# A change to a kernel

A Trainium2 kernel in raw Bass. Each change is traced through the code before it is run; then its result is given, and at the end why.

## The inputs

From the reference program:

~~~python
D_MODEL = 1024
BATCH = 1
SEQ = 256
DEPTH = 1
CHUNK = 64
Q_BLOCK = 128
HEAD_DIM = 64
N_HEADS_SB = 8
N_HEADS_FOX = 8
D_SB = N_HEADS_SB * HEAD_DIM
D_FOX = N_HEADS_FOX * HEAD_DIM
N_BRANCH = 2
IN_SIZES = (D_SB, D_SB, D_SB, D_SB,
            D_FOX, D_FOX, D_FOX, D_FOX,
            N_HEADS_FOX,
            N_BRANCH * D_MODEL)
D_IN = sum(IN_SIZES)
EPS = 1e-6
NEG_BIG = -1e30
D_MIX = D_MODEL
D_ATTN = D_MIX // 2
D_CONV = D_MIX - D_ATTN
N_HEADS = D_ATTN // HEAD_DIM
N_KV = 2
HPG = N_HEADS // N_KV
KV_DIM = N_KV * HEAD_DIM
N_MIX_GROUPS = D_MIX // HEAD_DIM
CONV_WIDTH = 3
CMP_LEN = 32
CMP_STRIDE = 16
CMP_HIDDEN = 256
SLC_LEN = 64
N_SELECT = 16
WINDOW = 512
N_BUCKETS = 32
MAX_DISTANCE = 128
N_GROUPS = 8
EXPERTS_PER_GROUP = 8
N_EXPERTS = N_GROUPS * EXPERTS_PER_GROUP
TOP_K = 2
D_EXPERT = D_MODEL // 2
MOE_BLOCK = 128
FORCED_SCORE = 1e4
N_IN = D_ATTN + 6 * KV_DIM + 3 * N_HEADS + 3 * D_CONV
_drawn_inputs = setup_inputs
def setup_inputs(seed=0):
    out = dict(first_inputs(seed))
    for name, value in second_inputs(seed + 1).items():
        if name != "x":
            out[name + "_2"] = value
    return out
def setup_inputs(seed=0):
    import zlib
    import numpy as np
    out = dict(_drawn_inputs(seed))
    spreads = {}
    factors = {'b_ada': 2.997,
     'norm_g': 5.418,
     'b_gate': 8.0,
     'b_ada_2': 3.965,
     'norm1_w_2': 5.784,
     'q_norm_w_2': 8.0,
     'k_norm_w_2': 8.0,
     'cmp_pos_k_2': 8.0,
     'cmp_pos_v_2': 3.098,
     'out_norm_w_2': 7.397,
     'norm2_w_2': 7.453,
     'b_group_2': 8.0,
     'b_expert_2': 8.0}
    for name, (base, spread) in spreads.items():
        noise = np.random.default_rng([zlib.crc32(name.encode()), seed]).standard_normal(out[name].shape)
        drawn = base * np.exp(spread * noise) if base else spread * noise
        out[name] = jnp.asarray(drawn.astype(out[name].dtype))
    for name, factor in factors.items():
        out[name] = (out[name] * factor).astype(out[name].dtype)
    return out
~~~

## The kernel

This version passes the check below. Parts that the changes do not touch are left out, as marked.

~~~python
from contextlib import ExitStack
import numpy as np
import concourse.bass as bass
from concourse import mybir
ALU = mybir.AluOpType
ACT = mybir.ActivationFunctionType
F32 = mybir.dt.float32
I32 = mybir.dt.int32
AX = mybir.AxisListType.X
P = 128
T = 256
TI = T // P
D = 1024
DC = D // P
HD = 64
H = 8
W5 = 512
EPS = 1e-6
NEG = -1e30
QSCALE = HD ** -0.5
NCMP = (T - 32) // 16 + 1
NE = 64
SLOTS = 32
ITEMS = 4
MAIN = NE // ITEMS
ROUNDS = MAIN + 2 * T // SLOTS // ITEMS
# ... lines 27 to 30 left out
PAIRS, ALL_PAIRS = MAIN // 2, ROUNDS // 2
C_ID, C_INV, C_GE, C_LE, C_LT, C_ONE, C_GT, C_IOTA, C_S1, C_S1C, C_S2, C_S2C = [k * P for k in range(12)]
C_NM = 12 * P
C_NS = C_NM + 256
C_D64 = C_NS + P
C_D8 = C_D64 + 64
C_THR = C_D8 + 8
# ... lines 38 to 58 left out
def build(nc, t, out):
    with ExitStack() as ctx:
        def sb(name, cols, dt=F32, parts=P):
            return ctx.enter_context(nc.sbuf_tensor(name, [parts, cols], dt))
        def sem(name):
# ... lines 64 to 69 stand in the diff
        x = sb("x_sb", TI * D)
        flex = sb("flex", 4096)
        hT, zS, PT = flex[:, 0:DC * T], flex[:, 2048:2816], flex[:, 2816:3584]
        hoT = sb("hoT", BM, parts=33)
        xn = sb("xn", TI * D)
# ... lines 75 to 79 left out
        U = sb("U", 2 * 384)
# ... lines 81 to 86 left out
        ab = sb("ab", 6 * DC)
        stat = sb("stat", 4 * 72)
        soft = sb("soft", 3 * 32)
        ssum = sb("ssum", 24)
        cm = sb("cm", 32)
        wf = sb("wf", DC * 8)
# ... lines 93 to 98 stand in the diff
        rbx = sb("rbx", 8)
        rt = sb("rt", 64)
        rGQ = sb("rGQ", 128)
        ids = sb("ids", 96, I32)
        def cc(o, n=P, parts=P):
            return cst[0:parts, o:o + n]
        IDN = cc(C_ID)
# ... lines 106 to 121 left out
        X = ar(9344, 1024)
# ... lines 123 to 145 left out
        sel, wsel, wc = (U[:, k * 256:(k + 1) * 256] for k in range(3))
        rL = Pb[:, 0:144]
# ... lines 148 to 153 stand in the diff
            return ring[:, s * 4096:(s + 1) * 4096]
        def mslot(q):
# ... lines 156 to 177 left out
        unit_done = [sem("unit_done0"), sem("unit_done1")]
        unit_free = [sem("unit_free0"), sem("unit_free1")]
        (misc_done, misc_free, mod_ok, mod2_sum, tr_done, tr_free, e_sig) = [
            sem(n) for n in ("misc_done", "misc_free", "mod_ok", "mod2_sum", "tr_done", "tr_free", "e_sig")]
        (st_z, st_zc, st_ln, st_L, st_Lm, st_c, st_w, st_pv) = [
            sem(n) for n in ("st_z", "st_zc", "st_ln", "st_L", "st_Lm", "st_c", "st_w", "st_pv")]
        (fx_u, fx_z, fx_m, fx_p, fx_sc, fx_pv) = [
            sem(n) for n in ("fx_u", "fx_z", "fx_m", "fx_p", "fx_sc", "fx_pv")]
        names = ("f_e f_l f_lf ya_ok mg_ok x_ok sq_ok qk_ok cp_T cp_X cp_h cp_e cp_H cp_w2 cp_v cp_k cp_z cp_s "
# ... lines 187 to 194 stand in the diff
        dve_ch, act_ch = sem("dve_chain"), sem("act_chain")
        def colchunk(w, c0, n=W5):
# ... lines 197 to 219 left out
        WO2 = len(chunks)
        chunks += [colchunk(t["w_out_2"][0], n * W5) for n in range(2)]
        NCH = len(chunks)
# ... lines 223 to 226 left out
        def cview(n):
            a, b = chunks[n][1]
            return ringv(n)[:, 0:a * b].rearrange("p (a b) -> p a b", a=a)
        def unit_read(u):
            return unit_done[u % 2], u // 2 + 1
        read_by = [(mod_raw, n + 1) for n in range(4)]
# ... lines 233 to 247 left out
        hT3 = hT[:].rearrange("p (c t) -> p c t", c=DC)
        x3 = x[:].rearrange("p (i d) -> p i d", i=TI)
        xn3 = xn[:].rearrange("p (i d) -> p i d", i=TI)
# ... lines 251 to 269 left out
        xe3 = xe.rearrange("p (c n) -> p c n", c=DC)
        actT3 = actT.rearrange("p (j n) -> p j n", j=4)
        sel3 = sel.rearrange("p (i n) -> p i n", i=TI)
        wsel3 = wsel.rearrange("p (i n) -> p i n", i=TI)
# ... lines 274 to 276 left out
        MS, VA, RS, TM = (stat[:, k * 72:(k + 1) * 72] for k in range(4))
        SM, MX, CO = (soft[:, k * 32:(k + 1) * 32] for k in range(3))
        NRM = [(2, P), (2, P), (2, P), (12, P), (12, P), (2, 16), (16, P), (16, P), (1, P), (1, P)]
        NO = [sum(w for w, _ in NRM[:k]) for k in range(len(NRM) + 1)]
        JA, JB = PT[:, 0:W5], Pb[:, 0:W5]
        block = ctx.enter_context(nc.Block())
        @block.sync
        def _(sp):
            sp.dma_start(cst[:, 0:2 * P], t["constants"][:, 0:2 * P]).then_inc(ld_id, 16)
            for n in range(NCH):
                if n == 1:
                    sp.dma_start(x3, t["x"][0].rearrange("(i p) d -> p i d", p=P)).then_inc(ld_x, 16)
                if n >= RING:
                    sp.wait_ge(*read_by[n - RING])
                sp.dma_start(cview(n), chunks[n][0]).then_inc(ring_in[n % RING], 16)
            w1, w3, w2 = t["w1_2"][0], t["w3_2"][0], t["w2_2"][0]
            def load(half, g, e, expert):
                slots, _ = group_of(half, g)
                q = slots[e]
                w = (w1, w3, w2)[g][bass.ds(expert, 1)] if not isinstance(expert, int) else (w1, w3, w2)[g][expert:expert + 1]
                src = w.rearrange("o (p r) n -> p (o r n)", p=P)
# ... lines 298 to 304 stand in the diff
                        sp.wait_ge(sem_, value)
# ... lines 306 to 328 left out
        def _(pe):
# ... lines 330 to 335 left out
            def unit_bank():
                u = units[0]
                if u >= 2:
                    pe.wait_ge(unit_free[u % 2], u // 2)
                units[0] += 1
                return u % 2
# ... lines 342 to 356 left out
            def to_features(src3, i, k):
                pe.wait_ge(xn_done, k)
                for c in range(DC):
                    mm = pe.transpose(ps[:, (2, 5)[i] + c // 4, (c % 4) * P:(c % 4 + 1) * P],
                                      src3[:, i, c * P:(c + 1) * P], IDN)
                mm.then_inc(xt_done, 1)
# ... lines 363 to 386 left out
            def token_unit(lhs3, i, rhs, kc_, n=W5):
                b = unit_bank()
                for c in range(kc_):
                    mm = pe.matmul(ps[:, b, 0:n], lhs3[:, c, i * P:(i + 1) * P], rhs[:, c, :],
                                   start=c == 0, stop=c == kc_ - 1)
                mm.then_inc(unit_done[b], 1)
# ... lines 393 to 706 left out
            for half, bank in ((1, 2), (0, 5)):
                for i in range(TI):
                    pe.wait_ge(xn_done, 7 + 2 * (1 - half) + i)
                    for c in range(4):
# ... lines 711 to 769 stand in the diff
                                           skip_group_check=True)
                    mm.then_inc(mring_free, 1)
                pe.wait_ge(m_a, it + 1)
                pe.wait_ge(m_wc, it + 1)
# ... lines 774 to 779 stand in the diff
                    pe.wait_ge(mring_in[q], landed(k, fill))
                for j in range(4):
                    for n in range(2):
                        for e in range(ITEMS):
                            o = j * D + n * W5
                            mm = pe.matmul(ps[32 * e:32 * e + 32, 2 + n, :], actT3[:, j, 32 * e:32 * e + 32],
                                           mslot(slots[e])[:, o:o + W5], start=j == 0, stop=j == 3,
                                           skip_group_check=True)
                mm.then_inc(mring_free, 1)
                pe.wait_ge(m_ye, it + 1)
                for c in range(4):
                    i, n = c // 2, c % 2
                    mm = pe.matmul(ps[:, (7, 6, 4, 5)[c], :], wc3[:, i, :], ye[:, n * W5:(n + 1) * W5],
# ... lines 793 to 799 stand in the diff
            with pe.If(n_over > 0):
                with pe.Fori(PAIRS, ALL_PAIRS) as k:
                    for half in range(2):
                        round_(k, half)
        @block.scalar
        def _(act):
            n_ch = [0]
            def link(ins):
                n_ch[0] += 1
                ins.then_inc(act_ch, 1)
                act.wait_ge(act_ch, n_ch[0])
# ... lines 811 to 814 left out
            def squares(out_, src, width, acc_):
                act.activation(out_, src, ACT.Square, scale=width ** -0.5, accum_out=acc_).then_inc(ms_done, 1)
                n_ms[0] += 1
            def to_hT(a, i, k, bank=(2, 5)):
                act.wait_ge(xt_done, k)
                for c in range(4):
                    dst, src = hT3[:, c, i * P:(i + 1) * P], ps[:, bank[i], c * P:(c + 1) * P]
                    if a is None:
                        ins = act.copy(dst, src)
                    elif a[1] is None:
                        ins = act.activation(dst, src, ACT.Copy, scale=a[0][:, c:c + 1])
                    else:
                        ins = act.activation(dst, src, ACT.Identity, scale=a[0][:, c:c + 1], bias=a[1][:, c:c + 1])
                ins.then_inc(hta_done, 1)
# ... lines 829 to 974 left out
            for w in range(10):
# ... lines 976 to 1009 left out
                if w == 7:
                    act.wait_ge(tr_done, trs[0] + 1)
                    act.copy(PcT, ps[:, 4, :]).then_inc(tr_free, 1)
                    trs[0] += 1
            for i in range(TI):
                act.wait_ge(att_ok, i + 1)
                act.activation(hT[:, D + i * W5:D + (i + 1) * W5], xn3[:, i, W5:D], ACT.Square,
                               scale=HD ** -0.5).then_inc(sq_ok, 1)
            act.wait_ge(cp_p, 1)
            for i in range(TI):
                act.activation(hT[:, i * W5:(i + 1) * W5], ps[:, 5 + i, :], ACT.Square,
# ... lines 1021 to 1051 stand in the diff
                    round_(it)
        @block.vector
        def _(dve):
            n_ch = [0]
            def link(ins):
                n_ch[0] += 1
                ins.then_inc(dve_ch, 1)
                dve.wait_ge(dve_ch, n_ch[0])
            def bc(ap, n):
                return bass.AP(tensor=ap.tensor, offset=ap.offset, ap=list(ap.ap) + [[0, n]])
# ... lines 1062 to 1075 left out
            def to_hT(a, i, k, bank=(3, 6)):
                dve.wait_ge(xt_done, k)
                for c in range(4, DC):
                    dst, src = hT3[:, c, i * P:(i + 1) * P], ps[:, bank[i], (c - 4) * P:(c - 3) * P]
                    if a is None:
                        ins = dve.tensor_copy(dst, src)
                    elif a[1] is None:
                        ins = dve.tensor_scalar(dst, src, a[0][:, c:c + 1], None, ALU.mult)
                    else:
                        ins = dve.tensor_scalar(dst, src, a[0][:, c:c + 1], a[1][:, c:c + 1], ALU.mult, ALU.add)
                ins.then_inc(htv_done, 1)
# ... lines 1087 to 1166 left out
            for u in range(26):
# ... lines 1168 to 1221 left out
                if u == 23:
# ... lines 1223 to 1226 left out
                    for i in range(TI):
# ... lines 1228 to 1230 left out
                        dve.tensor_tensor(s8, s8, bc(CO[:, i:16:2], HD), ALU.mult).then_inc(ya_ok, 1)
# ... lines 1232 to 1234 left out
                if 1 <= u <= 2 * MODQ:
                    mod2_part((u - 1) // 2, (u - 1) % 2)
# ... lines 1237 to 1242 stand in the diff
                    for n in range(2):
                        u = 24 + 4 * b + 2 * i + n
# ... lines 1245 to 1273 left out
            def residual(u, o, i, n, done):
                unit_wait(u)
                dve.tensor_tensor(tmp, grow[:, o + n * W5:o + (n + 1) * W5], ps[:, u % 2, :],
                                  ALU.mult).then_inc(unit_free[u % 2], 1)
                dve.wait_ge(unit_free[u % 2], u // 2 + 1)
                xs = x3[:, i, n * W5:(n + 1) * W5]
                ins = dve.tensor_tensor(xs, xs, tmp, ALU.add)
                if done:
                    ins.then_inc(x_ok, 1)
                else:
                    link(ins)
# ... lines 1285 to 1397 left out
            for half in (1, 0):
                dve.wait_ge(sq_ok, 4 if half else 6)
# ... lines 1400 to 1403 left out
                for i in range(TI):
                    dst = xn3[:, i, half * W5:(half + 1) * W5].rearrange("p (h d) -> p h d", d=HD)
                    src = dst if half else ps[:, 5 + i, :].rearrange("p (h d) -> p h d", d=HD)
# ... lines 1407 to 1493 stand in the diff
                for i in range(TI):
                    ins = dve.scalar_tensor_tensor(sel3[:, i, :], iota, p2[i], sel3[:, i, :], ALU.is_equal, ALU.add)
# ... lines 1496 to 1530 stand in the diff
                for k in range(4):
                    dve.wait_ge(m_cb, it * 4 + (k + 1))
                    a_ = x3[:, k // 2, (k % 2) * W5:(k % 2 + 1) * W5]
                    ins = dve.tensor_tensor(a_, a_, ps[:, (7, 6, 4, 5)[k], :], ALU.add)
                    if k < 3:
                        link_(ins)
                    else:
# ... lines 1538 to 1549 stand in the diff
            for r, a in rw:
# ... lines 1551 to 1560 left out
            wr3 = wr[:].rearrange("p (c n) -> p c n", c=DC)
# ... lines 1562 to 1589 left out
            for h in range(H):
# ... lines 1591 to 1595 left out
                pool.tensor_scalar(u[:, 256:384], cc(C_LE), fl[:, 56 + h:57 + h], None, ALU.mult).then_inc(fx_u, 1)
            pool.wait_ge(misc_free, 17)
            pool.dma_start(bias_dram.rearrange("q h m -> h q m"),
                           bass.AP(tensor=bR.tensor, offset=bR.offset, ap=[bR.ap[0], [0, P], [1, BM]])).then_inc(st_bias, 16)
            pool.wait_ge(st_bias, 16)
            pool.wait_ge(x_ok, 1)
            pool.dma_start(B, bass.AP(tensor=bias_dram.tensor, offset=P - 1, ap=[[H * BM - 1, P], [BM, H], [1, BW]])) \
# ... lines 1603 to 1608 stand in the diff
            for i in range(TI):
                pool.wait_ge(unit_free[i], 23)
# ... lines 1611 to 1616 stand in the diff
        "norm2_w_2", "w_group_2", "b_group_2", "w_expert_2", "b_expert_2", "w1_2", "w3_2", "w2_2"]
# ... lines 1618 to 1630 left out
~~~

## The check

Each version is built for the chip and then run in the instruction-level simulator with its race detector on. The run must end, and the outputs must be finite and agree with the reference within bounds. A version can fail by a data race, a semaphore race, a deadlock, NaN or inf, wrong values, a read of memory that it has not written, or a refusal by the build. The simulator fills memory that was never written with NaN and refuses most reads of bytes that still belong to an earlier tile. The race detector takes semaphore waits and drains, with what follows from them, as order. Queue order serves between TensorE's matmuls and transposes, except in the row-tile case below; on another engine it does not order a compute instruction's write after an earlier compute instruction's read, whatever the distance. It also counts as data races, when nothing orders them, two engines on one PSUM bank and 32-partition quadrant, reads included; two matmuls from different row tiles of one tiling mode into one bank and quadrant; and two Pool instructions in which different Q7 cores both read or both write the same 16 partitions, the cores being counted from each operand's start partition. A wait on an engine's compute instruction covers its earlier compute instructions. Most reads of SBUF or PSUM bytes last written under another tensor's name are refused, padding included.

## Change 1, to the kernel above

~~~diff
--- before.py
+++ after.py
@@ -64,6 +64,7 @@
             return ctx.enter_context(nc.semaphore(name))
         ps = ctx.enter_context(nc.psum_tensor("ps", [P, 8, W5], F32))
         bias_dram = nc.dram_tensor("bias_dram", [P, H, BM], F32).ap()
+        wr_dram = nc.dram_tensor("wr_dram", [D, 72], F32).ap()
         ring = sb("ring", RING * 4096)
         arena = sb("arena", 16384)
         cst = sb("cst", C_N)
@@ -93,6 +94,7 @@
         fl = sb("fl", 6 * 16)
         bfr = sb("bfr", 8)
         wr = sb("wr", DC * 72)
+        wrs = sb("wrs", DC * 72)
         br = sb("br", 72)
         w2c = sb("w2c", 2 * 2 * HD)
         pcol = sb("pcol", 3 * DC)
@@ -148,6 +150,7 @@
         rE, rO1, rO2, rA = (Pb[:, 144 + k * P:144 + (k + 1) * P] for k in range(4))
         cmpi = Pb[:, 656:736]
         rP, nb128, rT = (R[:, k * P:(k + 1) * P] for k in range(3))
+        rW = rE
         rG, rQ = rGQ[:, 0:64], rGQ[:, 64:128]
         def ringv(n):
             s = n % RING
@@ -187,8 +190,10 @@
                  "cp_x cp_p cp_n cv_w cv_w2 rb_ok pad_ok att_ok ld_bg").split()
         (f_e, f_l, f_lf, ya_ok, mg_ok, x_ok, sq_ok, qk_ok, cp_T, cp_X, cp_h, cp_e, cp_H, cp_w2, cp_v, cp_k, cp_z,
          cp_s, cp_x, cp_p, cp_n, cv_w, cv_w2, rb_ok, pad_ok, att_ok, ld_bg) = [sem(n) for n in names]
-        (r_lg, r_s, r_e, r_A, r_rk, r_nb, r_st, r_ci, r_it, ids_ok) = [
-            sem(n) for n in ("r_lg", "r_s", "r_e", "r_A", "r_rk", "r_nb", "r_st", "r_ci", "r_it", "ids_ok")]
+        (r_lg, r_s, r_e, r_A, r_rk, r_nb, r_st, r_ci, r_it, ids_ok, r_rn, r_xn) = [
+            sem(n) for n in ("r_lg", "r_s", "r_e", "r_A", "r_rk", "r_nb", "r_st", "r_ci", "r_it", "ids_ok", "r_rn", "r_xn")]
+        wsh_ok, wsc_ok, wsum_done, st_wr, ld_wr = [sem(n) for n in ("wsh_ok", "wsc_ok", "wsum_done", "st_wr", "ld_wr")]
+        hx_a, hx_v, o_ch = sem("hx_a"), sem("hx_v"), sem("o_ch")
         (m_sel, m_wsel, m_d, m_xe, m_e, m_a, m_at, m_atc, m_ye, m_cb, m_cbf, m_wt, m_wc, m_ch) = [
             sem(n) for n in ("m_sel", "m_wsel", "m_d", "m_xe", "m_e", "m_a", "m_at", "m_atc", "m_ye", "m_cb", "m_cbf",
                              "m_wt", "m_wc", "m_ch")]
@@ -298,7 +303,7 @@
                 sp.dma_start(mslot(q), src).then_inc(mring_in[q], 16)
             out_of_arena = [(att_ok, 2), (cp_p, 1)]
             first = [[read_by[NCH - 4]], [read_by[NCH - 3]], out_of_arena, [], [],
-                     [read_by[NCH - 2]], [read_by[NCH - 1]], [(r_lg, 1)]]
+                     [read_by[NCH - 2]], [read_by[NCH - 1]], [(r_lg, 2)]]
             for g in range(2):
                 for e in range(ITEMS):
                     for sem_, value in first[4 * g + e]:
@@ -711,59 +716,97 @@
                         mm = pe.transpose(ps[:, bank + i, c * P:(c + 1) * P],
                                           xn3[:, i, (4 * half + c) * P:(4 * half + c + 1) * P], IDN)
                     mm.then_inc(xt_done, 1)
+            def x_features(i, n):
+                pe.wait_ge(x_ok, 4 + 2 * i + n + 1)
+                for c in range(4):
+                    bank = 3 if i == n == 1 and c >= 2 else (2, 5)[i] + n
+                    mm = pe.transpose(ps[:, bank, c * P:(c + 1) * P],
+                                      x3[:, i, (4 * n + c) * P:(4 * n + c + 1) * P], IDN)
+                mm.then_inc(xt_done, 1)
+            def logits(i, n, value_a, value_v):
+                pe.wait_ge(hx_a, value_a)
+                pe.wait_ge(hx_v, value_v)
+                for c in range(4 * n, 4 * n + 4):
+                    mm = pe.matmul(ps[:, (7, 4)[i], 0:72], hT3[:, c, i * P:(i + 1) * P],
+                                   wrs[:, c * 72:(c + 1) * 72], start=c == 0, stop=c == DC - 1, skip_group_check=True)
+                return mm
+            pe.wait_ge(misc_free, misc[0])
+            pe.wait_ge(wsh_ok, 1)
+            for c in range(DC):
+                mm = pe.matmul(ps[:, 7, 144:216], cc(C_ONE), wrs[:, c * 72:(c + 1) * 72], start=c == 0, stop=c == DC - 1)
+            mm.then_inc(wsum_done, 1)
             for i in range(TI):
                 pe.wait_ge(hta_done, 7 + i)
                 pe.wait_ge(htv_done, 7 + i)
                 for n in range(2):
                     if i == 0:
                         chunk_in(WO2 + n)
-                    if i == n == 1:
-                        to_features(xn3, 0, 11)
-                    token_unit(hT3, i, cview(WO2 + n), DC)
-            for i in range(TI):
-                if i:
-                    to_features(xn3, i, 11 + i)
-                pe.wait_ge(hta_done, 9 + i)
-                pe.wait_ge(htv_done, 9 + i)
-                for c in range(DC):
-                    mm = pe.matmul(ps[:, 7, i * 72:(i + 1) * 72], hT3[:, c, i * P:(i + 1) * P],
-                                   wr[:, c * 72:(c + 1) * 72], start=c == 0, stop=c == DC - 1)
-            mm.then_inc(r_lg, 1)
+                    if i == 0:
+                        token_unit(hT3, i, cview(WO2 + n), DC)
+                        continue
+                    x_features(0, n)
+                    if n == 0:
+                        token_unit(hT3, i, cview(WO2 + n), DC)
+                        continue
+                    b = unit_bank()
+                    for c in range(DC):
+                        if c == 4:
+                            pe.wait_ge(ld_wr, 16)
+                            logits(0, 0, 1, 0)
+                            logits(0, 1, 2, 0).then_inc(r_lg, 1)
+                            x_features(1, 0)
+                        mm = pe.matmul(ps[:, b, :], hT3[:, c, P:T], cview(WO2 + n)[:, c, :], start=c == 0,
+                                       stop=c == DC - 1, skip_group_check=True)
+                    mm.then_inc(unit_done[b], 1)
+            logits(1, 0, 3, 0)
+            x_features(1, 1)
+            logits(1, 1, 4, 1).then_inc(r_lg, 1)
+            A3 = rA.rearrange("p (i e) -> p i e", i=TI)
+            RK, CNT = 256, 384
             pe.wait_ge(r_A, 1)
-            A3 = rA.rearrange("p (i e) -> p i e", i=TI)
-            pe.matmul(ps[:, 7, 0:64], cc(C_LT), A3[:, 0, :], start=True, stop=True)
-            pe.matmul(ps[:, 7, 64:128], cc(C_ONE), A3[:, 0, :], start=True, stop=False)
-            pe.matmul(ps[:, 7, 64:128], cc(C_LT), A3[:, 1, :], start=False, stop=True)
-            pe.matmul(ps[0:64, 7, 128:129], A3[:, 0, :], cst[:, C_ONE:C_ONE + 1], start=True, stop=False)
-            pe.matmul(ps[0:64, 7, 128:129], A3[:, 1, :], cst[:, C_ONE:C_ONE + 1], start=False,
-                      stop=True).then_inc(r_rk, 1)
-            pe.wait_ge(r_nb, 1)
-            pe.matmul(ps[:, 4, 192:256], nb128[0:64, :], cst[0:64, C_LT:C_LT + 64], start=True, stop=True)
-            pe.matmul(ps[:, 4, 256:257], nb128[0:64, :], cst[0:64, C_ONE:C_ONE + 1], start=True, stop=True)
-            pe.matmul(ps[0:64, 4, 257:258], cst[0:64, C_LE:C_LE + 64], nb128[0:64, 0:1], start=True,
-                      stop=True).then_inc(r_st, 1)
-            pe.wait_ge(r_ci, 1)
-            pe.matmul(ps[0:1, 5, 0:16], cst[0:64, C_ONE:C_ONE + 1], cmpi[0:64, 0:16], start=True,
-                      stop=True).then_inc(r_it, 1)
-            pe.wait_ge(ids_ok, 1)
-            def round_(k, half):
+            pe.matmul(ps[:, 7, RK:RK + 64], cc(C_LT), A3[:, 0, :], start=True, stop=True)
+            pe.matmul(ps[:, 7, RK + 64:RK + P], cc(C_ONE), A3[:, 0, :], start=True, stop=False)
+            pe.wait_ge(r_A, 2)
+            pe.matmul(ps[:, 7, RK + 64:RK + P], cc(C_LT), A3[:, 1, :], start=False, stop=True).then_inc(r_rk, 1)
+            def expert_counts():
+                for i in range(TI):
+                    mm = pe.matmul(ps[0:64, 3, CNT:CNT + 1], A3[:, i, :], cst[:, C_ONE:C_ONE + 1], start=i == 0, stop=i == 1)
+                mm.then_inc(r_rk, 1)
+            def block_starts():
+                pe.wait_ge(r_nb, 1)
+                pe.matmul(ps[:, 3, 0:64], nb128[0:64, :], cst[0:64, C_LT:C_LT + 64], start=True, stop=True)
+                pe.matmul(ps[:, 3, 64:65], nb128[0:64, :], cst[0:64, C_ONE:C_ONE + 1], start=True, stop=True)
+                pe.matmul(ps[0:64, 3, 65:66], cst[0:64, C_LE:C_LE + 64], nb128[0:64, 0:1], start=True,
+                          stop=True).then_inc(r_st, 1)
+            def block_experts():
+                pe.wait_ge(r_ci, 1)
+                pe.matmul(ps[0:1, 3, 66:82], cst[0:64, C_ONE:C_ONE + 1], cmpi[0:64, 0:16], start=True,
+                          stop=True).then_inc(r_it, 1)
+            def round_(k, half, first=False):
                 it = k * 2 + half
                 pe.wait_ge(m_sel, it + 1)
                 for c in range(DC):
                     for i in range(TI):
-                        mm = pe.matmul(ps[:, 4 + c // 4, (c % 4) * P:(c % 4 + 1) * P],
+                        mm = pe.matmul(ps[:, 4 + c // 2, (c % 2) * P:(c % 2 + 1) * P],
                                        xn3[:, i, c * P:(c + 1) * P], sel3[:, i, :], start=i == 0, stop=i == 1)
-                mm.then_inc(m_d, 1)
-                pe.wait_ge(m_wsel, it + 1)
-                for i in range(TI):
-                    mm = pe.transpose(ps[:, 6, i * P:(i + 1) * P], wsel3[:, i, :], IDN)
-                mm.then_inc(m_wt, 1)
-                pe.wait_ge(m_xe, it * 2 + 2)
+                    if c % 4 == 3:
+                        mm.then_inc(m_d, 1)
+                if first:
+                    expert_counts()
                 for g in range(2):
                     slots, fill = group_of(half, g)
+                    if g == 1:
+                        pe.wait_ge(m_wsel, it + 1)
+                        for i in range(TI):
+                            mm = pe.transpose(ps[:, 6, i * P:(i + 1) * P], wsel3[:, i, :], IDN)
+                        mm.then_inc(m_wt, 1)
+                        if first:
+                            block_starts()
                     for q in slots:
                         pe.wait_ge(mring_in[q], landed(k, fill))
                     for c in range(DC):
+                        if g == 0 and c % 4 == 0:
+                            pe.wait_ge(m_xe, it * 4 + 2 + c // 2)
                         for e in range(ITEMS):
                             mm = pe.matmul(ps[32 * e:32 * e + 32, g, :], xe3[:, c, 32 * e:32 * e + 32],
                                            mslot(slots[e])[:, c * W5:(c + 1) * W5], start=c == 0, stop=c == DC - 1,
@@ -774,6 +817,9 @@
                 for j in range(4):
                     mm = pe.transpose(ps[:, 6, j * P:(j + 1) * P], hA[:, j::4], IDN)
                 mm.then_inc(m_at, 1)
+                if first:
+                    block_experts()
+                    pe.wait_ge(ids_ok, 1)
                 pe.wait_ge(m_atc, it + 1)
                 slots, fill = group_of(half, 2)
                 for q in slots:
@@ -793,7 +839,11 @@
                                    start=True, stop=True)
                     mm.then_inc(m_cb, 1)
                 pe.wait_ge(m_cbf, it + 1)
-            with pe.Fori(0, PAIRS) as k:
+            for i in range(TI):
+                pe.wait_ge(r_xn, i + 1)
+            for half in range(2):
+                round_(0, half, half == 0)
+            with pe.Fori(1, PAIRS) as k:
                 for half in range(2):
                     round_(k, half)
             n_over = pe.value_load(ids[0:1, 16:17], min_val=0, max_val=16)
@@ -1021,31 +1071,47 @@
                                scale=HD ** -0.5).then_inc(sq_ok, 1)
             for i in range(TI):
                 to_hT((colB[:, 72:80], None), i, 9 + i, (5, 6))
+            def x_columns(i, n, c1=4):
+                act.wait_ge(xt_done, 11 + 2 * i + n)
+                act.copy(hT3[:, 4 * n:4 * n + c1, i * P:(i + 1) * P],
+                         ps[:, (2, 5)[i] + n, 0:c1 * P].rearrange("p (c t) -> p c t", c=c1)).then_inc(hx_a, 1)
+            def normed(i):
+                act.wait_ge(r_rn, i + 1)
+                act.activation(xn3[:, i, :].rearrange("p (c q) -> p c q", c=DC),
+                               x3[:, i, :].rearrange("p (q c) -> p c q", c=DC), ACT.Copy,
+                               scale=RS[:, NO[8 + i]:NO[8 + i] + 1]).then_inc(r_xn, 1)
             for i in range(TI):
                 for n in range(2):
                     act.wait_ge(x_ok, 4 + 2 * i + n + 1)
                     act.wait_ge(ms_done, n_ms[0])
-                    squares(JA, x3[:, i, n * W5:(n + 1) * W5], D, ssum[:, 12 + 2 * i + n:13 + 2 * i + n])
-                    if i == 1 and n == 0:
-                        to_hT((ab[:, 32:40], ab[:, 40:48]), 0, 11)
-            to_hT((ab[:, 32:40], ab[:, 40:48]), 1, 12)
-            act.wait_ge(r_s, 1)
-            act.activation(rG[:, 0:16], rG[:, 0:16], ACT.Exp).then_inc(r_e, 1)
-            act.wait_ge(r_s, 2)
-            act.activation(rt[:, 8:10], rt[:, 6:8], ACT.Exp).then_inc(r_e, 1)
-            act.wait_ge(ids_ok, 1)
+                    squares(U[:, 0:W5], x3[:, i, n * W5:(n + 1) * W5], D, ssum[:, 12 + 2 * i + n:13 + 2 * i + n])
+                    if i == n == 1:
+                        x_columns(1, 1, 2)
+                    elif i == 1:
+                        x_columns(0, 1)
+                        normed(0)
+                        x_columns(1, 0)
+                    elif n == 1:
+                        x_columns(0, 0)
+            normed(1)
+            for i in range(TI):
+                act.wait_ge(r_s, i + 1)
+                act.activation(rG[:, 8 * i:8 * i + 8], rG[:, 8 * i:8 * i + 8], ACT.Exp)
+                act.activation(rt[:, 8 + i:9 + i], rt[:, 6 + i:7 + i], ACT.Exp).then_inc(r_e, 1)
             def round_(it):
-                act.wait_ge(m_d, it + 1)
-                for c in range(4):
-                    ins = act.activation(xe3[:, c, :], ps[:, 4, c * P:(c + 1) * P], ACT.Identity,
-                                   scale=ab[:, 32 + c:33 + c], bias=ab[:, 40 + c:41 + c])
-                ins.then_inc(m_xe, 1)
+                for h in range(2):
+                    act.wait_ge(m_d, it * 2 + (h + 1))
+                    for c in range(4 * h, 4 * h + 2):
+                        ins = act.activation(xe3[:, c, :], ps[:, 4 + 2 * h, (c % 2) * P:(c % 2 + 1) * P], ACT.Identity,
+                                             scale=ab[:, 32 + c:33 + c], bias=ab[:, 40 + c:41 + c])
+                    ins.then_inc(m_xe, 1)
                 act.wait_ge(mring_free, it * GROUPS + 1)
                 act.activation(hE, ps[:, 0, :], ACT.Exp, scale=-1.0).then_inc(m_e, 1)
                 act.wait_ge(m_at, it + 1)
                 act.copy(actT, ps[:, 6, :]).then_inc(m_atc, 1)
             with act.Fori(0, MAIN) as it:
                 round_(it)
+            act.wait_ge(ids_ok, 1)
             n_over = act.value_load(ids[0:1, 16:17], min_val=0, max_val=16)
             with act.If(n_over > 0):
                 with act.Fori(MAIN, ROUNDS) as it:
@@ -1237,6 +1303,7 @@
             for o, sh, sc, g in ((16, 0, 8, colB[:, 56:64]), (32, 24, 32, pcol[:, 16:24])):
                 dve.tensor_copy(ab[:, o + 8:o + 16], mod2c[:, sh:sh + 8])
                 link(dve.scalar_tensor_tensor(ab[:, o:o + 8], mod2c[:, sc:sc + 8], 1.0, g, ALU.add, ALU.mult))
+            dve.tensor_copy(rt[:, 62:63], ab[:, 47:48]).then_inc(ab2_ok, 1)
             tmp = zS[:, 0:W5]
             for b in range(2):
                 for i in range(TI):
@@ -1407,87 +1474,128 @@
                     dve.tensor_tensor(dst, src, bc(r[:, i * H:(i + 1) * H], HD), ALU.mult).then_inc(xn_done, 1)
             for i in range(TI):
                 to_hT((colB[:, 72:80], None), i, 7 + i, (2, 3))
-            for i in range(TI):
-                for n in range(2):
-                    residual(50 + 2 * i + n, D, i, n, True)
-                    dve.wait_ge(x_ok, 4 + 2 * i + n + 1)
-                    if i == 1 and n == 0:
-                        to_hT((ab[:, 32:40], ab[:, 40:48]), 0, 11)
+            L3 = rL.rearrange("p (i n) -> p i n", i=2)
+            E3 = rE.rearrange("p (i e) -> p i e", i=2)
+            E4 = rE.rearrange("p (i g e) -> p i g e", i=2, g=8)
+            A3 = rA.rearrange("p (i e) -> p i e", i=2)
+            O1 = rO1.rearrange("p (i e) -> p i e", i=2)
+            O2 = rO2.rearrange("p (i e) -> p i e", i=2)
+            P3 = rP.rearrange("p (i e) -> p i e", i=2)
+            W3 = rW.rearrange("p (i e) -> p i e", i=2)
+            G2 = rG[:, 0:16].rearrange("p (i g) -> p i g", i=2)
+            PG = rG[:, 32:48].rearrange("p (i g) -> p i g", i=2)
+            T3 = rT.rearrange("p (i e) -> p i e", i=2)
+            RK, CNT = 256, 384
+            desc8, desc64 = cst[:, C_D8:C_D8 + 8], cst[:, C_D64:C_D64 + 64]
+            def rb(ap, n):
+                return bass.AP(tensor=ap.tensor, offset=ap.offset, ap=[ap.ap[0], [0, 2], [1, n]])
+            def stream_factor(i):
                 dve.wait_ge(ms_done, 10 + 2 * i + 2)
                 o = NO[norm_k[0]]
                 q = 12 + 2 * i
                 link(dve.tensor_tensor(MS[:, o:o + 1], ssum[:, q:q + 1], ssum[:, q + 1:q + 2], ALU.add))
                 r = root(MS[:, o:o + 1])
-                dve.tensor_scalar(xn3[:, i, :].rearrange("p (c q) -> p c q", c=DC),
-                                  x3[:, i, :].rearrange("p (q c) -> p c q", c=DC), r, None,
-                                  ALU.mult).then_inc(xn_done, 1)
-            to_hT((ab[:, 32:40], ab[:, 40:48]), 1, 12)
-            L3 = rL.rearrange("p (i n) -> p i n", i=2)
-            E3 = rE.rearrange("p (i e) -> p i e", i=2)
-            E4 = rE.rearrange("p (i g e) -> p i g e", i=2, g=8)
-            O1 = rO1.rearrange("p (i e) -> p i e", i=2)
-            O2 = rO2.rearrange("p (i e) -> p i e", i=2)
-            P3 = rP.rearrange("p (i e) -> p i e", i=2)
-            G2 = rG[:, 0:16].rearrange("p (i g) -> p i g", i=2)
-            OG = rG[:, 16:32].rearrange("p (i g) -> p i g", i=2)
-            PG = rG[:, 32:48].rearrange("p (i g) -> p i g", i=2)
-            T3 = rT.rearrange("p (i e) -> p i e", i=2)
-            def rb(ap, n):
-                return bass.AP(tensor=ap.tensor, offset=ap.offset, ap=[ap.ap[0], [0, 2], [1, n]])
-            def first_max(dst3, src3, desc, n, mx, scratch3):
-                link(dve.tensor_reduce(mx, src3, AX, ALU.max))
-                link(dve.tensor_tensor(scratch3, src3, bc(mx, n), ALU.is_equal))
-                link(dve.tensor_tensor(scratch3, scratch3, rb(desc, n), ALU.mult))
-                link(dve.tensor_reduce(rt[:, 30:32], scratch3, AX, ALU.max))
-                link(dve.tensor_tensor(dst3, scratch3, bc(rt[:, 30:32], n), ALU.is_equal))
-            dve.wait_ge(r_lg, 1)
-            link(dve.tensor_tensor(L3, ps[:, 7, 0:144].rearrange("p (i n) -> p i n", i=2), rb(br[:, 0:72], 72), ALU.add))
-            first_max(OG, L3[:, :, 0:8], cst[:, C_D8:C_D8 + 8], 8, rt[:, 0:2], PG)
-            dve.tensor_tensor(G2, L3[:, :, 0:8], bc(rt[:, 0:2], 8), ALU.subtract).then_inc(r_s, 1)
-            link(dve.tensor_scalar(PG, OG, -NEG, NEG, ALU.mult, ALU.add))
-            for i in range(TI):
-                e3 = L3[:, i, 8:72].rearrange("p (g e) -> p g e", g=8)
-                link(dve.tensor_tensor(E4[:, i], e3, bc(OG[:, i, :], 8), ALU.mult))
-                link(dve.tensor_tensor(E4[:, i], E4[:, i], bc(PG[:, i, :], 8), ALU.add))
-            first_max(O1, E3, cst[:, C_D64:C_D64 + 64], 64, rt[:, 2:4], T3)
-            link(dve.scalar_tensor_tensor(rE, rO1, -3e30, rE, ALU.mult, ALU.add))
-            first_max(O2, E3, cst[:, C_D64:C_D64 + 64], 64, rt[:, 4:6], T3)
-            dve.tensor_tensor(rA, rO1, rO2, ALU.add).then_inc(r_A, 1)
-            dve.tensor_tensor(rt[:, 6:8], rt[:, 4:6], rt[:, 2:4], ALU.subtract).then_inc(r_s, 1)
-            dve.wait_ge(r_e, 2)
-            link(dve.tensor_reduce(rt[:, 10:12], G2, AX, ALU.add))
-            link(dve.tensor_scalar(rt[:, 12:14], rt[:, 8:10], 1.0, None, ALU.add))
-            link(dve.tensor_tensor(rt[:, 10:12], rt[:, 10:12], rt[:, 12:14], ALU.mult))
-            link(dve.reciprocal(rt[:, 14:16], rt[:, 10:12]))
-            link(dve.tensor_tensor(rt[:, 16:18], rt[:, 14:16], rt[:, 8:10], ALU.mult))
+                dve.tensor_copy(rt[:, 60 + i:61 + i], r).then_inc(r_rn, 1)
+                return r
+            def two_experts(i, r):
+                l, e, t_ = L3[:, i, :], E3[:, i, :], T3[:, i, :]
+                col = lambda k: rt[:, k + i:k + i + 1]
+                dve.wait_ge(r_lg, i + 1)
+                link(dve.scalar_tensor_tensor(l, ps[:, (7, 4)[i], 0:72], r, br[:, 0:72], ALU.mult, ALU.add))
+                link(dve.tensor_reduce(col(0), l[:, 0:8], AX, ALU.max))
+                link(dve.scalar_tensor_tensor(PG[:, i, :], l[:, 0:8], col(0), desc8, ALU.is_equal, ALU.mult))
+                link(dve.tensor_reduce(col(30), PG[:, i, :], AX, ALU.max))
+                link(dve.tensor_scalar(PG[:, i, :], PG[:, i, :], col(30), NEG, ALU.is_lt, ALU.mult))
+                link(dve.tensor_tensor(E4[:, i], l[:, 8:72].rearrange("p (g e) -> p g e", g=8), bc(PG[:, i, :], 8), ALU.add))
+                link(dve.tensor_reduce(col(2), e, AX, ALU.max))
+                link(dve.scalar_tensor_tensor(t_, e, col(2), desc64, ALU.is_equal, ALU.mult))
+                link(dve.tensor_reduce(col(32), t_, AX, ALU.max))
+                link(dve.tensor_scalar(O1[:, i, :], t_, col(32), None, ALU.is_equal))
+                link(dve.scalar_tensor_tensor(e, O1[:, i, :], -3e30, e, ALU.mult, ALU.add))
+                link(dve.tensor_reduce(col(4), e, AX, ALU.max))
+                link(dve.scalar_tensor_tensor(t_, e, col(4), desc64, ALU.is_equal, ALU.mult))
+                link(dve.tensor_reduce(col(34), t_, AX, ALU.max))
+                dve.scalar_tensor_tensor(A3[:, i, :], t_, col(34), O1[:, i, :], ALU.is_equal, ALU.add).then_inc(r_A, 1)
+                dve.tensor_tensor(G2[:, i, :], l[:, 0:8], bc(rt[:, i:i + 1], 8)[:, 0, :], ALU.subtract)
+                dve.tensor_scalar(O2[:, i, :], t_, col(34), None, ALU.is_equal)
+                dve.tensor_tensor(col(6), col(4), col(2), ALU.subtract).then_inc(r_s, 1)
+            def two_weights():
+                dve.wait_ge(r_e, 2)
+                link(dve.tensor_reduce(rt[:, 10:12], G2, AX, ALU.add))
+                link(dve.tensor_scalar(rt[:, 12:14], rt[:, 8:10], 1.0, None, ALU.add))
+                link(dve.tensor_tensor(rt[:, 10:12], rt[:, 10:12], rt[:, 12:14], ALU.mult))
+                link(dve.reciprocal(rt[:, 14:16], rt[:, 10:12]))
+                link(dve.tensor_tensor(rt[:, 16:18], rt[:, 14:16], rt[:, 8:10], ALU.mult))
+                for i in range(TI):
+                    ins = dve.tensor_scalar(W3[:, i, :], O1[:, i, :], rt[:, 14 + i:15 + i], None, ALU.mult)
+                link(ins)
+                for i in range(TI):
+                    ins = dve.scalar_tensor_tensor(W3[:, i, :], O2[:, i, :], rt[:, 16 + i:17 + i], W3[:, i, :],
+                                                   ALU.mult, ALU.add)
+                link(ins)
+            dve.wait_ge(wsum_done, 1)
+            link(dve.tensor_tensor(br[:, 0:72], br[:, 0:72], ps[:, 7, 144:216], ALU.add))
+            residual(50, D, 0, 0, True)
+            dve.wait_ge(x_ok, 5)
+            residual(51, D, 0, 1, True)
+            dve.wait_ge(x_ok, 6)
+            r0 = stream_factor(0)
+            residual(52, D, 1, 0, True)
+            dve.wait_ge(x_ok, 7)
+            two_experts(0, r0)
+            residual(53, D, 1, 1, True)
+            dve.wait_ge(x_ok, 8)
+            dve.wait_ge(xt_done, 14)
+            dve.tensor_copy(hT3[:, 6:8, P:T], ps[:, 3, 256:512].rearrange("p (c t) -> p c t", c=2)).then_inc(hx_v, 1)
+            r1 = stream_factor(1)
+            two_experts(1, r1)
             dve.wait_ge(r_rk, 1)
-            link(dve.tensor_copy(rt[0:64, 20:21], ps[0:64, 7, 128:129]))
-            link(dve.tensor_scalar(rt[0:64, 22:30], cst[0:64, C_THR:C_THR + 8], rt[0:64, 20:21], None, ALU.is_lt))
-            link(dve.tensor_reduce(rt[0:64, 21:22], rt[0:64, 22:30], AX, ALU.add))
-            dve.tensor_scalar(nb128[0:64, :], cst[0:64, C_ONE:C_ONE + P], rt[0:64, 21:22], None, ALU.mult).then_inc(r_nb, 1)
-            link(dve.tensor_copy(rP, ps[:, 7, 0:128]))
-            dve.wait_ge(r_st, 1)
+            link(dve.scalar_tensor_tensor(rP, ps[:, 7, RK:RK + P], 1.0, rA, ALU.add, ALU.mult))
+            sel4 = sel.rearrange("p (i e s) -> p i e s", i=TI, e=ITEMS)
+            wsel4 = wsel.rearrange("p (i e s) -> p i e s", i=TI, e=ITEMS)
+            place = cst[:, C_IOTA + 1:C_IOTA + 1 + SLOTS]
+            place4 = bass.AP(tensor=place.tensor, offset=place.offset, ap=[place.ap[0], [0, TI], [0, ITEMS], [1, SLOTS]])
+            def of_round(a3, it):
+                return bc(a3[:, :, bass.ds(it * ITEMS, ITEMS)], SLOTS)
+            def select(it):
+                dve.tensor_tensor(sel4, of_round(P3, it), place4, ALU.is_equal).then_inc(m_sel, 1)
+            def select_weights(it):
+                dve.wait_ge(m_sel, it + 1)
+                dve.tensor_tensor(wsel4, sel4, of_round(W3, it), ALU.mult).then_inc(m_wsel, 1)
+            def further_blocks():
+                dve.wait_ge(r_rk, 2)
+                link(dve.tensor_copy(rt[0:64, 20:21], ps[0:64, 3, CNT:CNT + 1]))
+                link(dve.tensor_scalar(rt[0:64, 22:30], cst[0:64, C_THR:C_THR + 8], rt[0:64, 20:21], None, ALU.is_lt))
+                link(dve.tensor_reduce(rt[0:64, 21:22], rt[0:64, 22:30], AX, ALU.add))
+                dve.tensor_scalar(nb128[0:64, :], cst[0:64, C_ONE:C_ONE + P], rt[0:64, 21:22], None,
+                                  ALU.mult).then_inc(r_nb, 1)
             e32 = T3[:, 0, :]
-            link(dve.tensor_scalar(e32, cst[:, C_D64:C_D64 + 64], -float(SLOTS), float(SLOTS * NE), ALU.mult, ALU.add))
-            link(dve.scalar_tensor_tensor(T3[:, 1, :], ps[:, 4, 192:256], float(SLOTS), e32, ALU.mult, ALU.subtract))
-            link(dve.tensor_scalar(T3[:, 1, :], T3[:, 1, :], float(SLOTS * (NE - 1)), None, ALU.add))
-            link(dve.tensor_copy(rt[0:64, 20:21], ps[0:64, 4, 257:258]))
-            dve.tensor_scalar(cmpi[0:64, 0:16], cst[0:64, C_IOTA:C_IOTA + 16], rt[0:64, 20:21], None,
-                              ALU.is_ge).then_inc(r_ci, 1)
-            link(dve.tensor_scalar(rE, rP, float(SLOTS), None, ALU.is_ge))
-            link(dve.tensor_tensor(E3, E3, rb(T3[:, 1, :], 64), ALU.mult))
-            link(dve.tensor_tensor(rP, rP, rE, ALU.add))
-            link(dve.tensor_tensor(P3, P3, rb(e32, 64), ALU.add))
-            for o, dst in ((rO1, rQ[:, 0:2]), (rO2, rQ[:, 2:4])):
-                link(dve.tensor_tensor(rE, o, rP, ALU.mult))
-                link(dve.tensor_reduce(dst, E3, AX, ALU.add))
-            dve.wait_ge(r_it, 1)
-            link(dve.tensor_scalar(ids[0:1, 0:16], ps[0:1, 5, 0:16], float(NE - 1), None, ALU.min))
-            dve.tensor_copy(ids[0:1, 16:17], ps[0:1, 4, 256:257]).then_inc(ids_ok, 1)
-            LINKS = 11
+            def block_ends():
+                dve.wait_ge(r_st, 1)
+                link(dve.tensor_scalar(e32, desc64, -float(SLOTS), float(SLOTS * NE), ALU.mult, ALU.add))
+                link(dve.scalar_tensor_tensor(T3[:, 1, :], ps[:, 3, 0:64], float(SLOTS), e32, ALU.mult, ALU.subtract))
+                link(dve.tensor_scalar(T3[:, 1, :], T3[:, 1, :], float(SLOTS * (NE - 1)), None, ALU.add))
+                link(dve.tensor_copy(rt[0:64, 20:21], ps[0:64, 3, 65:66]))
+                dve.tensor_scalar(cmpi[0:64, 0:16], cst[0:64, C_IOTA:C_IOTA + 16], rt[0:64, 20:21], None,
+                                  ALU.is_ge).then_inc(r_ci, 1)
+            def block_ids():
+                dve.wait_ge(r_it, 1)
+                link(dve.tensor_scalar(ids[0:1, 0:16], ps[0:1, 3, 66:82], float(NE - 1), None, ALU.min))
+                dve.tensor_copy(ids[0:1, 16:17], ps[0:1, 3, 64:65]).then_inc(ids_ok, 1)
+            LINKS = 6
             iota = cc(C_IOTA)
             p1, p2 = ([rQ[:, 2 * k + i:2 * k + i + 1] for i in range(TI)] for k in range(2))
-            def select(link_):
+            def further_places():
+                link(dve.tensor_scalar(rP, rP, -1.0, None, ALU.add))
+                link(dve.tensor_scalar(rA, rP, float(SLOTS), None, ALU.is_ge))
+                link(dve.tensor_tensor(A3, A3, rb(T3[:, 1, :], 64), ALU.mult))
+                link(dve.tensor_tensor(rP, rP, rA, ALU.add))
+                link(dve.tensor_tensor(P3, P3, rb(e32, 64), ALU.add))
+                for o, dst in ((rO1, rQ[:, 0:2]), (rO2, rQ[:, 2:4])):
+                    link(dve.tensor_tensor(rA, o, rP, ALU.mult))
+                    link(dve.tensor_reduce(dst, A3, AX, ALU.add))
+                link(dve.tensor_scalar(rQ[:, 0:4], rQ[:, 0:4], float(-P * MAIN), None, ALU.add))
+            def select_further(link_):
                 for i in range(TI):
                     ins = dve.tensor_scalar(sel3[:, i, :], iota, p1[i], None, ALU.is_equal)
                 link_(ins)
@@ -1496,35 +1604,53 @@
                 ins.then_inc(m_sel, 1)
                 for i in range(TI):
                     dve.tensor_scalar(wsel3[:, i, :], iota, p1[i], rt[:, 14 + i:15 + i], ALU.is_equal, ALU.mult)
-                    link_(dve.tensor_scalar(rT, iota, p2[i], rt[:, 16 + i:17 + i], ALU.is_equal, ALU.mult))
-                    ins = dve.tensor_tensor(wsel3[:, i, :], wsel3[:, i, :], rT, ALU.add)
+                    link_(dve.tensor_scalar(nb128, iota, p2[i], rt[:, 16 + i:17 + i], ALU.is_equal, ALU.mult))
+                    ins = dve.tensor_tensor(wsel3[:, i, :], wsel3[:, i, :], nb128, ALU.add)
                     if i == 0:
                         link_(ins)
                     else:
                         ins.then_inc(m_wsel, 1)
-            select(link)
-            def round_(it):
+            O_LINKS = 5
+            def round_(it, first=False, last=False, further=None):
                 j = [0]
                 def link_(ins):
                     j[0] += 1
                     ins.then_inc(m_ch, 1)
                     dve.wait_ge(m_ch, it * LINKS + j[0])
-                dve.wait_ge(m_d, it + 1)
-                for c in range(4, DC):
-                    ins = dve.tensor_scalar(xe3[:, c, :], ps[:, 5, (c - 4) * P:(c - 3) * P], ab[:, 32 + c:33 + c],
-                                            ab[:, 40 + c:41 + c], ALU.mult, ALU.add)
-                ins.then_inc(m_xe, 1)
-                dve.wait_ge(m_wt, it + 1)
-                dve.tensor_copy(wc, ps[:, 6, 0:256]).then_inc(m_wc, 1)
+                for h in range(2):
+                    dve.wait_ge(m_d, it * 2 + (h + 1))
+                    for c in range(4 * h + 2, 4 * h + 4):
+                        ins = dve.tensor_scalar(xe3[:, c, :], ps[:, 5 + 2 * h, (c % 2) * P:(c % 2 + 1) * P],
+                                                ab[:, 32 + c:33 + c], ab[:, 40 + c:41 + c], ALU.mult, ALU.add)
+                    ins.then_inc(m_xe, 1)
+                if first:
+                    two_weights()
+                    select_weights(0)
+                    further_blocks()
                 dve.wait_ge(m_e, it + 1)
                 link_(dve.tensor_scalar(hE, hE, 1.0, None, ALU.add))
                 link_(dve.reciprocal(hE, hE))
                 link_(dve.tensor_tensor(hE, hE, ps[:, 0, :], ALU.mult))
+                dve.wait_ge(m_wt, it + 1)
+                dve.tensor_copy(wc, ps[:, 6, 0:256]).then_inc(m_wc, 1)
                 dve.wait_ge(mring_free, it * GROUPS + 2)
                 dve.tensor_tensor(hA, hE, ps[:, 1, :], ALU.mult).then_inc(m_a, 1)
-                link_(dve.tensor_scalar(rQ[:, 0:4], rQ[:, 0:4], float(-P), None, ALU.add))
-                dve.wait_ge(m_wsel, it + 1)
-                select(link_)
+                if first:
+                    block_ends()
+                if further is not None:
+                    n = [0]
+                    def link_o(ins):
+                        n[0] += 1
+                        ins.then_inc(o_ch, 1)
+                        dve.wait_ge(o_ch, further * O_LINKS + n[0])
+                    link_o(dve.tensor_scalar(rQ[:, 0:4], rQ[:, 0:4], float(-P), None, ALU.add))
+                    select_further(link_o)
+                    assert n[0] == O_LINKS
+                elif not last:
+                    select(it + 1)
+                    select_weights(it + 1)
+                if first:
+                    block_ids()
                 dve.wait_ge(mring_free, it * GROUPS + 3)
                 dve.tensor_tensor(ye, ps[:, 2:4, :].rearrange("p a b -> p (a b)"), grow[:, 2 * D:3 * D],
                                   ALU.mult).then_inc(m_ye, 1)
@@ -1538,12 +1664,17 @@
                         ins.then_inc(m_cbf, 1)
                 dve.wait_ge(m_cbf, it + 1)
                 assert j[0] == LINKS
-            with dve.Fori(0, MAIN) as it:
+            select(0)
+            round_(0, first=True)
+            with dve.Fori(1, MAIN - 1) as it:
                 round_(it)
+            round_(MAIN - 1, last=True)
             n_over = dve.value_load(ids[0:1, 16:17], min_val=0, max_val=16)
             with dve.If(n_over > 0):
+                further_places()
+                select_further(link)
                 with dve.Fori(MAIN, ROUNDS) as it:
-                    round_(it)
+                    round_(it, further=it - MAIN)
         @block.gpsimd
         def _(pool):
             rw = [(0, t["c_2"]), (8, t["b_ada_2"]), (56, t["norm1_w_2"]), (64, t["norm2_w_2"]), (72, t["out_norm_w_2"])]
@@ -1603,6 +1734,15 @@
                 .then_inc(ld_bias, 16)
             for a in (X, HTv, Vbd, Pc):
                 pool.memset(a, 0.0).then_inc(pad_ok, 1)
+            pool.wait_ge(ab2_ok, 1)
+            wrs3 = wrs[:].rearrange("p (c n) -> p c n", c=DC)
+            def over_72(col):
+                return bass.AP(tensor=col.tensor, offset=col.offset, ap=[col.ap[0], [1, DC], [0, 72]])
+            pool.tensor_tensor(wrs3, wr3, over_72(ab[:, 40:48]), ALU.mult).then_inc(wsh_ok, 1)
+            pool.wait_ge(wsh_ok, 1)
+            pool.tensor_tensor(wr3, wr3, over_72(ab[:, 32:40]), ALU.mult).then_inc(wsc_ok, 1)
+            pool.wait_ge(wsc_ok, 1)
+            pool.dma_start(wr_dram.rearrange("(p c) n -> p (c n)", p=P), wr[:]).then_inc(st_wr, 16)
             for k in range(3):
                 pool.dma_start(cw[:, k * W5:(k + 1) * W5], rows(t["conv_w_2"], k * W5, W5)).then_inc(ld_cw, 16)
             pool.wait_ge(ld_cw, 48)
@@ -1611,6 +1751,9 @@
                 for k in range(3):
                     pool.tensor_tensor(cwp[k][:, i, :], cu3[:, i, :], cw[:, k * W5:(k + 1) * W5],
                                        ALU.mult).then_inc((cv_w, cv_w, cv_w2)[k], 1)
+            pool.wait_ge(st_wr, 16)
+            pool.wait_ge(wsum_done, 1)
+            pool.dma_start(wrs3, wr_dram.rearrange("(c p) n -> p c n", p=P)).then_inc(ld_wr, 16)
 _INS = ["x", "c", "w_ada", "b_ada", "norm_g", "w_in", "b_forget", "w_o_sb", "w_o_fox", "b_gate", "w_out", "final_g",
         "c_2", "w_ada_2", "b_ada_2", "norm1_w_2", "w_in_2", "q_norm_w_2", "k_norm_w_2", "cmp_pos_k_2", "cmp_pos_v_2",
         "cmp_k_w1_2", "cmp_k_w2_2", "cmp_v_w1_2", "cmp_v_w2_2", "conv_w_2", "out_norm_w_2", "w_out_2", "rel_bias_2",
~~~

### Trace

1. The hunks, in order.
- New DRAM tensor `wr_dram`, new SBUF tensor `wrs` (576 columns), `rW = rE`, and new semaphores. The last gate in `first` moves to `(r_lg, 2)`.
- PE: `x_features` uses banks 2, 3, 5 and 6, logits use banks 7 and 4, and the shift sum uses bank 7 columns 144:216. Ranks sit in bank 7, block arithmetic in bank 3, and the gather fills banks 4 to 7. `m_d` counts two per round and `m_xe` four. The first round is peeled.
- ACT: `x_columns`, `normed`, split Exp, and `xe3` filled in two halves.
- DVE: an `ab2_ok` signal, per-tile routing, selection straight from P3 and W3, `xe3` in two halves, and peeled first and last rounds.
- Pool: scaled router weights and a round trip through `wr_dram`.

2. Is the router algebra kept? `wr` is multiplied by `ab[:, 32:40]` in the (p c) layout. It is stored with "(p c) n -> p (c n)" and loaded with "(c p) n -> p c n". `x_features` transposes contiguous columns, so chunk c, partition p is column c*128+p, which agrees. The shift sum joins `br`, and the logits use `r` as multiplier. The values are equal up to rounding.

3. Are the Pool steps ordered? `wsh_ok` is awaited before `wr3` is overwritten, and `wsc_ok` before the store. `st_wr` 16 and `wsum_done` 1 are both awaited before `wrs3` is loaded. PE waits for `ld_wr` 16 before any logits. Both Pool inputs are SBUF, which the engine can reach. The declaration of `ab2_ok` and the wait for the load of `wr` lie in left-out lines and stay undecided.

4. Does the streamed tail deadlock? Transposes of x raise `xt_done` to 11, 12, 13 and 14.
- PE: x_features(0,0) needs `x_ok` 5, then unit 52. x_features(0,1) needs `x_ok` 6. Chunks 0 to 3 of unit 53 follow, then logits(0) needs `hx_a` 2, then x_features(1,0) needs `x_ok` 7.
- ACT gives `hx_a` 1 after `x_ok` 6, and 2 after `x_ok` 7.
- DVE gives `x_ok` 7 in residual(52), ahead of `two_experts(0)`, so nothing circles.
- residual(53) follows unit 53, and logits(1,1) needs `hx_a` 4 and `hx_v` 1, both of which follow `xt_done` 14. The chain runs through.

5. Is hT overwritten too early? `x_columns(1, 0)` writes chunks 0:4 of tile 1 after `xt_done` 13. That transpose stands after matmuls 0 to 3 of unit 53, and PE matmuls complete in order. Chunks 4:8 are written after `xt_done` 14, behind the whole unit. In bank 3, x_features(1,1) writes columns 256:512 only after `hx_a` 3, past ACT's read for (0,1).

6. Do bank 7 and bank 3 collide between engines? DVE reads the shift sum before residual(50), and logits(0,0) depends on `x_ok` 5 from that residual. The rank matmul follows `r_A` 1, and DVE reads ranks before select(0), which gates the gather through `m_sel`. In bank 3, counts are read before `r_nb`, starts before `r_ci`, and ids before `ids_ok`. PE awaits each of those before its next write there, the last one before the w2 matmuls.

7. Chain counts. A round makes three links on `hE` and three in the combine, which is LINKS = 6. The further path makes 1+1+3 = 5, which is O_LINKS. Select of the next round follows both `m_d` values and `m_wt`.

8. Now `xe3`. PE issues all eight gather chunks and signals `if c % 4 == 3: mm.then_inc(m_d, 1)`, giving `m_d` 1 and 2 in round 0 with no wait between them. ACT, h=0, writes chunks 0 and 1 and raises `m_xe`; h=1 awaits `m_d` 2, writes chunks 4 and 5 and raises it again. DVE, h=0, writes chunks 2 and 3 and raises it; h=1 writes 6 and 7 and raises it.

9. Which increments meet PE's wait? At g=0, c=0 the line is `pe.wait_ge(m_xe, it * 4 + 2 + c // 2)`, so 2 in round 0. The intended pair is ACT h=0 and DVE h=0. Does anything keep ACT's h=1 increment behind DVE's h=0? ACT's second half waits only on `m_d` 2. PE posts that without hearing from DVE, and banks 4 to 7 need no release in between. So ACT h=0 plus ACT h=1 gives 2 while DVE has yet to write chunks 2 and 3. PE then reads `xe3[:, 2, ...]` and `xe3[:, 3, ...]` at c=2 and c=3 with no order to DVE's writes. Two DVE halves could equally meet it while ACT's chunks 0 and 1 are missing.

10. Does another wait cover the gap? `mring_in` concerns weights only, and the next `m_xe` wait stands at c=4, value 4, after the reads of chunks 2 and 3. `m_wsel` is awaited only at g=1. In a middle round, it=7, the wait is 30 against a base of 28, with the same ambiguity. At it=15 it is 62 against 60. The earlier code waited for the full count `it * 2 + 2`, which only both engines' increments could reach, so this ambiguity is new.

11. Weighing. Routing values, the tail's order and the bank handovers close on the printed lines. The fault is `m_xe`: one semaphore raised twice by each of two unordered engines, with a wait at the half count. By structure it is a wait that different increments can meet, present on every schedule. The data race on `xe3` chunks 2 and 3 follows from it and could be reported in its place. Forecast: the race detector refuses the version over the `m_xe` wait in the first round.

Verdict before the run: it fails with a semaphore race (chance of passing: 8 in 100).

### Result

The version failed with a semaphore race.

~~~text
SemaphoreRace: DVE (I-4651) increments semaphore 214:m_xe from 2 to 3 and is not ordered after PE (I-1953)'s wait for it >= 2, which can be met by Activation (I-3337) (incremented it to 2) and also by this update: on hardware the wait may pass after either.
~~~

## Trying a fix

Step 9 found this. In the first round DVE's increment of `m_xe` from 2 to 3 meets PE's wait for 2, already met by Activation's second half. Each engine needs its own count, so that a wait names one half of each.

~~~diff
--- before.py
+++ after.py
@@ -194,5 +194,5 @@
             sem(n) for n in ("r_lg", "r_s", "r_e", "r_A", "r_rk", "r_nb", "r_st", "r_ci", "r_it", "ids_ok", "r_rn", "r_xn")]
         wsh_ok, wsc_ok, wsum_done, st_wr, ld_wr = [sem(n) for n in ("wsh_ok", "wsc_ok", "wsum_done", "st_wr", "ld_wr")]
-        hx_a, hx_v, o_ch = sem("hx_a"), sem("hx_v"), sem("o_ch")
+        hx_a, hx_v, o_ch, m_xv = sem("hx_a"), sem("hx_v"), sem("o_ch"), sem("m_xv")
         (m_sel, m_wsel, m_d, m_xe, m_e, m_a, m_at, m_atc, m_ye, m_cb, m_cbf, m_wt, m_wc, m_ch) = [
             sem(n) for n in ("m_sel", "m_wsel", "m_d", "m_xe", "m_e", "m_a", "m_at", "m_atc", "m_ye", "m_cb", "m_cbf",
@@ -807,5 +807,6 @@
                     for c in range(DC):
                         if g == 0 and c % 4 == 0:
-                            pe.wait_ge(m_xe, it * 4 + 2 + c // 2)
+                            pe.wait_ge(m_xe, it * 2 + (1 + c // 4))
+                            pe.wait_ge(m_xv, it * 2 + (1 + c // 4))
                         for e in range(ITEMS):
                             mm = pe.matmul(ps[32 * e:32 * e + 32, g, :], xe3[:, c, 32 * e:32 * e + 32],
@@ -1623,5 +1624,5 @@
                         ins = dve.tensor_scalar(xe3[:, c, :], ps[:, 5 + 2 * h, (c % 2) * P:(c % 2 + 1) * P],
                                                 ab[:, 32 + c:33 + c], ab[:, 40 + c:41 + c], ALU.mult, ALU.add)
-                    ins.then_inc(m_xe, 1)
+                    ins.then_inc(m_xv, 1)
                 if first:
                     two_weights()
~~~

`m_xe` now counts only Activation's halves and `m_xv` only DVE's, two per round each. PE waits for 1 and then 2 of each above `it * 2`. The second increment of an engine follows its counted first one, and the next round's follow PE's later waits through `m_d`. One more semaphore must fit among the 256 on the core, of which some are reserved. A fault in the unprinted lines or the new router path could still show, but the printed orders close, so a pass is likely. Chance of passing: 80 in 100.

The patched version passed the check.

The run confirms that separate counts close the race and that no second fault stops the check; the patched version was not run on a chip. It cures the fault and keeps the gather in two halves. The first cause says "already met by Activation's second half", but the message names no half: Activation's first increment after DVE's first also makes 2. The streamed tail already counts the two engines apart, in `hx_a` and `hx_v`.

## Why change 1 failed

An increment that a wait did not count, and that can stand in for one it counted, is safe only when it is ordered after the wait or after the increments that the wait counted; this is a settled rule of the check. DVE's had neither order. Before the change each engine incremented once per round and PE waited for `it * 2 + 2`, which took both. On a chip engines synchronize only through semaphores, so PE could read unwritten `xe3` chunks. Chip effect: not run.

The trace in hindsight. Steps 8 and 9 decided it, and they hold. Recounted: waits of 2 and 4 in round 0, 30 over a base of 28 at it=7, 62 over 60 at it=15, six links per round and five on the further path.

Step 3 left the declaration of `ab2_ok` and the wait for the load of `wr` to left-out lines. The patched version keeps both as they were, so under the check that doubt is settled, as are the closings of steps 4 to 7. Step 11 left open whether the data race on `xe3` would be reported instead; the message names the semaphore race, and the patched version has neither.

To carry over. When a full-count wait on a semaphore raised by two engines is split into partial counts, check whether one engine's later increment can stand in for the other's earlier one; if nothing orders them, the partial wait does not prove both pieces were written.
